# Two-layer hybrid transformer: HGRN and window attention, full attention, gated FFNs

A Trainium2 kernel in Tile, and a series of changes to it. Each change is traced through the code, then its result is given.

The kernel runs 512 tokens of width 1024 through an even layer (a recurrent HGRN branch and window attention), an odd layer (attention with a relative bias, causal by blocks of 64 tokens) and a gated feed-forward block after each. Weights stream in as units of up to 1024 columns through `prep`, which splits each into a high and a low F32R part, and `mm3` sums three matmul products into one PSUM bank. The eight PSUM banks are divided by tag: three `mm`, one `po`, two `s` and two `t`. `project_out` projects back to the model width, applies the norms, adds to the residual tiles `h` and prepares the transposed input of the next block. Python generators in `self.bg` interleave projections with attention, and the framework derives the semaphore waits and slot releases that the data needs from the tiles that each instruction reads and writes.

## The inputs

The reference program's inputs, by name, type and shape:

~~~text
x: float32 [1, 512, 1024]
even_w_in: float32 [1, 1024, 2816]
even_w_out: float32 [1, 1024, 1024]
even_sinks: float32 [1, 8]
hgrn_lb_logits: float32 [2, 512]
hgrn_norm_w: float32 [1, 512]
odd_w_in: float32 [1, 1024, 3072]
odd_w_out: float32 [1, 1024, 1024]
odd_rel_bias: float32 [1, 16, 257]
ffn_w_up: float32 [2, 1024, 5632]
ffn_conv_w: float32 [2, 3, 2816]
ffn_conv_b: float32 [2, 2816]
ffn_w_down: float32 [2, 2816, 1024]
norm_w: float32 [2, 4, 1024]
~~~

## The kernel

This version passes the check below.

~~~python
from collections import deque
from contextlib import ExitStack
import numpy as np
import concourse.bass as bass
import concourse.bacc as bacc
import concourse.tile as tile
from concourse import mybir
from concourse.bass_utils import run_bass_kernel_spmd
from concourse.masks import make_identity
F32 = mybir.dt.float32
F32R = mybir.dt.float32r
BF16 = mybir.dt.bfloat16
I32 = mybir.dt.int32
AF = mybir.ActivationFunctionType
ALU = mybir.AluOpType
PSUM = bass.MemoryType.PSUM
P = 128
T = 512
NT = T // P
D = 1024
KD = D // P
DFF = 2816
NPAIR = DFF // P
HALVES = 2
PH = NPAIR // HALVES
EPS = 1e-6
NEG = -1e30
UW = 1024
LAG = 4
HB = 32
HALF = (slice(0, 64), slice(64, 128))
TOK = [slice(t * P, (t + 1) * P) for t in range(NT)]
FH = [slice(0, 512), slice(512, 1024)]
A, B = slice(0, 256), slice(256, 512)
FULL = slice(0, 512)
K_OUT = ((0, 2), (2, 4), (4, 6), (6, 8))
K_DOWN = ((0, 2), (2, 4), (4, 6), (6, 8), (8, 10), (10, 11))
RSQRT_SEED = float(0x5F3759DF - (1 << 22) - (1 << 30))
def _unit_list():
    units = []
    def qa(c):
        return np.concatenate([np.arange(c * 64, c * 64 + 64), np.arange((c + 4) * 64, (c + 4) * 64 + 64)])
    r = np.arange
    def panel(name, ks, c0):
        for k in ks:
            units.append((name, k, r(c0, c0 + 512)))
    def chunk(name, cols):
        units.append((name, (0, 8), cols))
    panel("ein", K_OUT, 1792)
    for h in range(4):
        chunk("ein", r(1280 + 128 * h, 1408 + 128 * h))
        chunk("ein", r(768 + 128 * h, 896 + 128 * h))
    chunk("ein", r(512, 640))
    chunk("ein", r(640, 768))
    for c in range(4):
        chunk("ein", qa(c))
    for h in range(4):
        chunk("ein", r(2304 + 128 * h, 2432 + 128 * h))
    for f in range(2):
        panel("eout", K_OUT, 512 * f)
    def ffn(layer):
        for s in range(HALVES):
            for c in range(s * PH, (s + 1) * PH):
                chunk(f"up{layer}", r(128 * c, 128 * c + 128))
                chunk(f"up{layer}", r(DFF + 128 * c, DFF + 128 * c + 128))
            for f in range(2):
                panel(f"down{layer}", [(s * PH + a, s * PH + b) for a, b in K_DOWN], 512 * f)
    ffn(0)
    panel("oin", K_OUT, 2048)
    for hp in range(8):
        if hp == 5:
            panel("oin", K_OUT, 2560)
        chunk("oin", r(128 * hp, 128 * hp + 128))
        chunk("oin", r(1024 + 128 * hp, 1152 + 128 * hp))
    for f in range(2):
        panel("oout", K_OUT, 512 * f)
    ffn(1)
    return units
UNITS = _unit_list()
POOL_LO = {[u[0] for u in UNITS].index(name) + j
           for name, js in (("up0", (2, 3, 4)), ("oin", (1,)), ("up1", (2, 3, 4))) for j in js}
UNIT_W = [(k1 - k0) * len(cols) for _, (k0, k1), cols in UNITS]
UNIT_OFF = np.concatenate([[0], np.cumsum(UNIT_W)])
PC_CW = 0
PC_CB = PC_CW + 2 * 3 * NPAIR
PC_LB = PC_CB + 2 * NPAIR
PC_SINK = PC_LB + 2 * 4
PC_GN = PC_SINK + 8
PC_N = PC_GN + 4
LINE = 32
PT_W = -(-PC_N // LINE) * LINE
PR_W = 257 + LINE - 1
PR_W -= PR_W % LINE
CC_COS, CC_SIN, CC_AM, CC_HM = 0, 512, 1024, 1280
CC_N = 1408
def _consts():
    c = np.zeros((P, CC_N), np.float32)
    half = 32
    inv = np.float32(10000.0) ** (-np.arange(0, 64, 2, dtype=np.float32) / np.float32(64))
    ang = np.arange(T, dtype=np.float32)[:, None] * inv[None, :].astype(np.float32)
    cos, sin = np.cos(ang).astype(np.float32).T, np.sin(ang).astype(np.float32).T
    for b in range(4):
        c[b * half:(b + 1) * half, CC_COS:CC_COS + T] = cos
        c[b * half:(b + 1) * half, CC_SIN:CC_SIN + T] = -sin if b % 2 == 0 else sin
    c[0:64, CC_AM + 192:CC_AM + 256] = NEG
    c[64:128, CC_AM:CC_AM + 64] = NEG
    m, l = np.arange(P)[:, None], np.arange(P)[None, :]
    c[:, CC_HM:CC_HM + P] = ((m // HB == l // HB) & (l >= m)).astype(np.float32)
    return c
class Net:
    def __init__(self, ctx, tc, x, w, par, nw, cst, relb, out):
        self.tc, self.nc = tc, tc.nc
        self.x, self.w, self.par, self.nw, self.cst, self.relb, self.out = x, w, par, nw, cst, relb, out
        pool = lambda name, bufs, **kw: ctx.enter_context(tc.tile_pool(name=name, bufs=bufs, **kw))
        self.cp = pool("cp", 1)
        self.hp = pool("hp", 1)
        self.xp = pool("xp", 1)
        self.yp = pool("yp", 4)
        self.wp = pool("wp", 5)
        self.sp = pool("sp", 2)
        self.pp = pool("pp", 2, space=PSUM)
        self.ui = 0
        self.bi = 0
        self.prepped = {}
        self.bg = deque()
        self.done = set()
    def later(self, name, steps):
        self.bg.append((name, steps))
    def step(self):
        while self.bg:
            name, steps = self.bg[0]
            went = next(steps, None)
            if went is not None:
                return went
            self.bg.popleft()
            self.done.add(name)
        return False
    def fill(self, n):
        for _ in range(n):
            self.step()
    @staticmethod
    def amid(steps, n, do):
        for i, went in enumerate(steps):
            yield went
            if i == n - 1:
                do()
    def need(self, name):
        while name not in self.done and self.step():
            pass
    def prep(self, i):
        if i in self.prepped or i >= len(UNITS):
            return
        nc, n = self.nc, UNIT_W[i]
        raw = self.wp.tile([P, UW], F32, tag="raw", bufs=3, name=f"wr{i}")
        hi = self.wp.tile([P, UW], F32R, tag="hi", name=f"wh{i}")
        lo = self.wp.tile([P, UW], F32R, tag="lo", name=f"wl{i}")
        o = int(UNIT_OFF[i]) * P
        nc.sync.dma_start(raw[:, :n], self.w[o:o + n * P].rearrange("(p n) -> p n", p=P))
        nc.scalar.copy(hi[:, :n], raw[:, :n])
        (nc.gpsimd if i in POOL_LO else nc.vector).tensor_sub(lo[:, :n], raw[:, :n], hi[:, :n].bitcast(F32))
        self.prepped[i] = (hi, lo)
    def unit(self, ahead=2):
        i = self.ui
        self.ui += 1
        for q in range(i, i + 1 + ahead):
            self.prep(q)
        hi, lo = self.prepped.pop(i)
        nk = UNITS[i][1][1] - UNITS[i][1][0]
        shp = lambda t: t[:, :UNIT_W[i]].rearrange("p (k n) -> p k n", k=nk)
        return shp(hi), shp(lo)
    def bank(self, tag, bufs):
        return self.pp.tile([P, T], F32, tag=tag, bufs=bufs, name=f"ps_{tag}")
    def bank6(self):
        self.bi += 1
        i = self.bi % 6
        return self.bank("s", 2) if i >= 4 else self.bank("po", 1) if i == 3 else self.bank("mm", 3)
    def bank4(self):
        self.bi += 1
        return self.bank("po", 1) if self.bi % 4 == 0 else self.bank("mm", 3)
    def mm3(self, ps, a, b, start, stop, skip=False):
        mm = self.nc.tensor.matmul
        mm(ps, a[0], b[0], start=start, stop=False, skip_group_check=skip)
        mm(ps, a[0], b[1], start=False, stop=False, skip_group_check=skip)
        mm(ps, a[1], b[0], start=False, stop=stop, skip_group_check=skip)
    def feat(self, xs, take, bank=None):
        ps = bank() if bank else self.bank("mm", 3)
        u = self.unit()
        for k in range(KD):
            self.mm3(ps, (u[0][:, k, :], u[1][:, k, :]), xs[k], k == 0, k == KD - 1)
            if k == KD - 1:
                take(ps)
            yield True
    def tok(self, ps, xs, us, t, first, last, ks=None):
        rows = {k: (u, k - k0) for (k0, k1), u in us for k in range(k0, k1)}
        rows = [(k, *rows[k]) for k in (ks or rows)]
        for i, (k, u, j) in enumerate(rows):
            while xs[k] is None:
                yield False
            x = tuple(a[:, TOK[t]] for a in xs[k])
            self.mm3(ps, x, (u[0][:, j, :], u[1][:, j, :]), first and i == 0, last and i == len(rows) - 1)
            yield True
    @staticmethod
    def run_all(steps):
        for _ in steps:
            pass
    def split(self, src, hi, lo, scale=None):
        nc = self.nc
        if scale is None:
            nc.scalar.copy(hi, src)
            nc.vector.tensor_sub(lo, src, hi.bitcast(F32))
        else:
            nc.scalar.activation(hi, src, AF.Identity, scale=scale)
            nc.vector.scalar_tensor_tensor(lo, src, scale, hi.bitcast(F32), op0=ALU.mult, op1=ALU.subtract)
    def small(self, n, name):
        return self.sp.tile([P, n], F32, tag=f"s{n}", bufs=16 if n == 1 else 8, name=name)
    def rsqrt(self, nv, n=1):
        v = self.nc.vector
        y, t = self.small(n, "rs"), self.small(n, "rt")
        v.tensor_scalar(y.bitcast(I32), nv.bitcast(I32), -0.5, RSQRT_SEED, op0=ALU.mult, op1=ALU.add)
        for _ in range(3):
            if n == 1:
                v.tensor_scalar(t, y, y, nv, op0=ALU.mult, op1=ALU.mult)
                v.tensor_scalar(y, t, 1.5, y, op0=ALU.add, op1=ALU.mult)
            else:
                v.tensor_mul(t, y, nv)
                v.tensor_mul(t, t, y)
                v.scalar_tensor_tensor(y, t, 1.5, y, op0=ALU.add, op1=ALU.mult)
        return y
    def wide(self, name):
        return self.sp.tile([P, D], F32, tag="wide", bufs=3, name=name)
    def norm_row(self, layer, i):
        w = self.sp.tile([P, D], F32, tag="nw", bufs=2, name=f"nw{layer}{i}")
        self.nc.sync.dma_start(w, self.nw[layer, i].partition_broadcast(P))
        return w
    def square_sum(self, src):
        j = self.sp.tile([P, D], BF16, tag="junk", bufs=1, name="junk")[:, :src.shape[1]]
        s = self.small(1, "ss")
        self.nc.scalar.activation(j, src, AF.Square, accum_out=s)
        return s
    def half_var(self, s, add):
        nv = self.small(1, "nv")
        self.nc.vector.tensor_scalar(nv, s, -0.5 / D, add, op0=ALU.mult, op1=ALU.add)
        return nv
    def new_x(self):
        xh = self.xp.tile([P, KD, T], F32R, tag="xh", name="xh")
        xl = self.xp.tile([P, KD, T], F32R, tag="xl", name="xl")
        return xh, xl
    def pre_norm(self, t, src, w, x, first=False):
        nc = self.nc
        s = self.square_sum(src)
        hw = self.wide("hw")
        if first:
            r = self.rsqrt(self.half_var(s, -0.5 * EPS))
            nc.vector.scalar_tensor_tensor(hw, src, r, w, op0=ALU.mult, op1=ALU.mult)
        else:
            nc.gpsimd.tensor_mul(hw, src, w)
            r = self.rsqrt(self.half_var(s, -0.5 * EPS))
            for f in FH:
                nc.scalar.mul(hw[:, f], hw[:, f], r)
        def turn():
            for a in range(2):
                ps = self.bank("t", 2)
                for k in range(4):
                    nc.tensor.transpose(ps[:, TOK[k]], hw[:, (4 * a + k) * P:(4 * a + k + 1) * P], self.ident)
                at = lambda z: z[:, 4 * a:4 * a + 4, TOK[t]]
                p3 = ps.rearrange("p (k n) -> p k n", n=P)
                nc.scalar.copy(at(x[0]), p3)
                nc.vector.tensor_sub(at(x[1]), p3, at(x[0]).bitcast(F32))
        return turn
    def chunks(self, x):
        return [(x[0][:, k, :], x[1][:, k, :]) for k in range(KD)]
    def start(self):
        nc = self.nc
        self.ident = self.cp.tile([P, P], F32, name="ident")
        zeros = self.hp.tile([P, D], F32, tag="h3", name="zeros").bitcast(BF16)[:, :T]
        self.pt = self.cp.tile([P, PT_W], F32, name="pt")[:, :PC_N]
        nc.vector.memset(zeros, 0.0)
        make_identity(nc, self.ident)
        warm = self.small(1, "warm")
        nc.vector.memset(warm, 0.0)
        nc.scalar.activation(warm, warm, AF.Exp)
        ps = self.bank("s", 2)
        def warm_up(n):
            for _ in range(n):
                nc.tensor.matmul(ps, zeros[:, 0:P], zeros, start=True, stop=True)
        warm_up(17)
        x = self.new_x()
        src = [self.yp.tile([P, D], F32, tag="y", name=f"x{t}") for t in range(NT)]
        load = lambda t: nc.sync.dma_start(src[t], self.x[TOK[t], :])
        load(0)
        w = self.norm_row(0, 0)
        load(1)
        for i in range(NT):
            self.prep(i)
        load(2)
        load(3)
        nc.sync.dma_start(self.pt, self.par)
        self.turns = [None] * NT
        for t in range(NT):
            self.turns[t] = self.pre_norm(t, src[t], w, x, t == 0)
            if t == 0:
                self.turn(0)
                warm_up(3)
        return self.chunks(x)
    def turn(self, t):
        f, self.turns[t] = self.turns[t], None
        if f:
            f()
    def project_out(self, xs, groups, prev, load, layer, wi, nlayer, nni, ready=None, order=None):
        nc = self.nc
        last = nlayer is None
        rows = lambda: (self.norm_row(layer, wi), None if last else self.norm_row(nlayer, nni))
        wy, wn = (None, None) if ready else rows()
        nx = None if last else self.new_x()
        if load:
            self.h = []
            for t in range(NT):
                h = self.hp.tile([P, D], F32, tag=f"h{t}", name=f"h{t}")
                nc.sync.dma_start(h, self.x[TOK[t], :])
                self.h.append(h)
        yw, s0 = [None] * NT, [None] * NT
        def take(t, f, ps):
            if f == 0:
                yw[t] = prev[t] if prev else self.yp.tile([P, D], F32, tag="y", name=f"y{t}")
            if prev is None:
                s = self.square_sum(ps)
                nc.vector.tensor_mul(yw[t][:, FH[f]], ps, wy[:, FH[f]])
            else:
                z = yw[t][:, FH[f]]
                nc.vector.tensor_add(z, ps, z)
                s = self.square_sum(z)
                nc.gpsimd.tensor_mul(z, z, wy[:, FH[f]])
            if f == 0:
                s0[t] = self.half_var(s, -0.5 * EPS)
            return s
        def finish(t, ps):
            s = take(t, 1, ps)
            r = self.rsqrt(self.half_var(s, s0[t]))
            h = self.h[t]
            if last:
                for f, q in zip(FH, (nc.sync, nc.scalar)):
                    nc.vector.scalar_tensor_tensor(h[:, f], yw[t][:, f], r, h[:, f], op0=ALU.mult, op1=ALU.add)
                    q.dma_start(self.out[TOK[t], f], h[:, f])
            else:
                nc.vector.scalar_tensor_tensor(h, yw[t], r, h, op0=ALU.mult, op1=ALU.add)
                self.turns[t] = self.pre_norm(t, h, wn, nx)
        ng = len(groups)
        if ready:
            us, pss = [], []
            def first():
                us.extend((ks, self.unit(ahead=0)) for ks in groups)
                for t in range(NT - 1):
                    pss.append(self.bank("mm", 3))
                    yield from self.tok(pss[t], xs, us, t, True, False, order[:-1])
            self.later("first", first())
            ready()
            self.need("first")
            wy, wn = rows()
            pss.append(self.bank("s", 2))
            self.run_all(self.tok(pss[-1], xs, us, NT - 1, True, False, order[:-1]))
            for t in range(NT):
                self.run_all(self.tok(pss[t], xs, us, t, False, True, order[-1:]))
                take(t, 0, pss[t])
            self.bi = 0
        else:
            pss = [self.bank4() for _ in range(NT)]
            for g, ks in enumerate(groups):
                u = self.unit()
                for t in range(NT):
                    self.run_all(self.tok(pss[t], xs, [(ks, u)], t, g == 0, g == ng - 1))
            for t in range(NT):
                take(t, 0, pss[t])
        pss = [self.bank4() for _ in range(NT)]
        nf = ng - 4
        for g, ks in enumerate(groups[:nf]):
            u = self.unit()
            for t in range(NT):
                self.run_all(self.tok(pss[t], xs, [(ks, u)], t, g == 0, False))
        us = [(ks, self.unit(ahead=0)) for ks in groups[nf:]]
        self.turns = [None] * NT
        for t in range(NT):
            for i, _ in enumerate(self.tok(pss[t], xs, us, t, nf == 0, True)):
                if i == LAG and t >= 2:
                    self.turn(t - 2)
            finish(t, pss[t])
        return None if last else self.chunks(nx)
    def value_panel(self, xs, dst):
        us = [(ks, self.unit(ahead=0)) for ks in K_OUT]
        for t in range(NT):
            self.turn(t)
            ps = self.bank("mm", 3)
            for i, _ in enumerate(self.tok(ps, xs, us, t, True, True)):
                if i == LAG and t < NT - 1:
                    self.turn(t + 1)
                if i == KD - 1:
                    self.nc.scalar.copy(dst[t], ps)
                yield True
    def even(self, xs):
        nc, tc = self.nc, self.tc
        with tc.tile_pool(name="ev", bufs=2) as ep:
            tl = lambda tag, name, bufs, dt=F32: ep.tile([P, T], dt, tag=tag, bufs=bufs, name=name)
            mx_tile = lambda i: tuple(ep.tile([P, T], F32R, tag="mix", bufs=16, name=f"m{x_}{i}") for x_ in "hl")
            cst = ep.tile([P, CC_N], F32, tag="cst", bufs=1, name="cst")
            sz, dd = (ep.tile([P, T], F32, tag=x_, bufs=1, name=x_) for x_ in ("sz", "dd"))
            nc.gpsimd.memset(sz, 0.0)
            nc.gpsimd.memset(dd, 0.0)
            fixed = ep.tile([P, 2 * LINE], F32, tag="fix", bufs=1, name="fix")
            taken = [0]
            def fix(n):
                taken[0] += n
                return fixed[:, taken[0] - n:taken[0]]
            lg = self.pt[:, PC_LB:PC_LB + 8]
            mx, e0, e1 = fix(4), fix(4), fix(4)
            nc.vector.tensor_max(mx, lg[:, 0:4], lg[:, 4:8])
            nc.vector.tensor_sub(e0, lg[:, 0:4], mx)
            nc.vector.tensor_sub(e1, lg[:, 4:8], mx)
            nc.scalar.activation(e0, e0, AF.Exp)
            nc.scalar.activation(e1, e1, AF.Exp)
            nc.vector.tensor_add(mx, e0, e1)
            nc.vector.reciprocal(mx, mx)
            c0, c1 = fix(4), fix(4)
            nc.vector.tensor_mul(c0, e0, mx)
            nc.vector.tensor_scalar(c1, c0, -0.5, 0.5, op0=ALU.mult, op1=ALU.add)
            nc.vector.tensor_scalar(c0, c0, 0.5, 0.5, op0=ALU.mult, op1=ALU.add)
            sink, nsink, hgn = self.pt[:, PC_SINK:PC_SINK + 8], fix(8), fix(4)
            nc.vector.tensor_scalar_mul(nsink, sink, -1.0)
            nc.vector.tensor_scalar_mul(hgn, self.pt[:, PC_GN:PC_GN + 4], 0.5)
            ibt = [self.yp.tile([P, D], F32, tag="y", name=f"ib{i}") for i in range(2)]
            ib = [ibt[t // 2][:, FH[t % 2]] for t in range(NT)]
            self.run_all(self.value_panel(xs, ib))
            nc.sync.dma_start(cst, self.cst)
            obt = [self.yp.tile([P, D], F32, tag="y", name=f"ob{i}") for i in range(2)]
            ob = [obt[h // 2][:, FH[h % 2]] for h in range(4)]
            mix = [None] * 8
            blk = lambda t: t.rearrange("p (b n) -> p b n", n=HB)
            quad = lambda t: t.rearrange("p (t b n) -> p t b n", b=P // HB, n=HB)
            def scaled(out, src, by, engine=nc.gpsimd):
                engine.tensor_mul(out, src, by.unsqueeze(3).to_broadcast(list(src.shape)))
            tabs = [ep.tile([P, NT, 16], F32, tag=f"tab{i}", bufs=1, name=f"tab{i}") for i in range(2)]
            for tab in tabs:
                nc.gpsimd.memset(tab, 1.0)
            def hgrn_in(h):
                ht = lambda i: self.hp.tile([P, D], F32, tag=f"h{i}", name=f"hg{h}{i}")
                h0, h1 = ht(2 * (h % 2)), ht(2 * (h % 2) + 1)
                f2, kk, F, kd = h0[:, FH[0]], h0[:, FH[1]], h1[:, FH[0]], h1[:, FH[1]]
                qd = tl("qd", "qd", 2)
                k2, q2 = (kk[:, z].rearrange("p (t b n) -> p t b n", b=2, n=HB) for z in (A, B))
                def forget(ps):
                    nc.scalar.activation(f2, ps, AF.Tanh, scale=0.5)
                    nc.vector.tensor_scalar(f2, f2, c1[:, h:h + 1], c0[:, h:h + 1], op0=ALU.mult, op1=ALU.add)
                    nc.gpsimd.tensor_scalar(kk, f2, -1.0, 1.0, op0=ALU.mult, op1=ALU.add)
                    nc.vector.tensor_copy(dd[:, ::HB], f2[:, ::HB])
                    nc.vector.memset(f2[:, ::HB], 0.0)
                    nc.vector.tensor_tensor_scan(F, f2, dd, 0.0, op0=ALU.mult, op1=ALU.add)
                    nc.vector.reciprocal(kd, F)
                    nc.vector.tensor_mul(kd, kd, kk)
                    nc.gpsimd.tensor_mul(blk(f2), blk(kd), blk(F)[:, :, HB - 1:].to_broadcast([P, T // HB, HB]))
                    tab = tabs[h % 2]
                    nc.vector.tensor_copy(tab[:, :, 1::4], quad(F)[:, :, :, HB - 1])
                    nc.vector.tensor_mul(tab[:, :, 2:13:10], tab[:, :, 1:14:12], tab[:, :, 5:10:4])
                    nc.vector.tensor_mul(tab[:, :, 3:12:8], tab[:, :, 2:13:10], tab[:, :, 9:4:-4])
                    nc.vector.tensor_mul(tab[:, :, 15], tab[:, :, 3], tab[:, :, 13])
                    scaled(k2, quad(f2)[:, :, 0:2], tab[:, :, 5:7])
                def query(ps):
                    nc.vector.tensor_mul(qd, ps, F)
                    scaled(q2, quad(qd)[:, :, 2:4], tabs[h % 2][:, :, 8:10], nc.vector)
                    scaled(quad(F), quad(f2), tabs[h % 2][:, :, 11:15])
                yield from self.feat(xs, forget)
                yield from self.feat(xs, query)
                heads[h] = (f2, kk, q2, F, kd, qd)
            heads = [None] * 4
            def hgrn(h):
                self.need(f"hg{h}")
                self.fill(8)
                ke, keT, q2, kt, kd, qd = heads[h]
                tab = tabs[h % 2]
                intra = self.bank("t", 2)
                for t in range(NT):
                    nc.tensor.matmul(intra[:, TOK[t]], kd[:, TOK[t]], qd[:, TOK[t]], start=True, stop=True)
                far = self.bank("s", 2)
                for t in range(NT):
                    o = t * P
                    nc.tensor.matmul(far[:, o:o + 64], ke[:, TOK[t]], quad(qd)[:, t, 1::2], start=True, stop=True)
                    nc.tensor.matmul(far[:, o + 64:o + P], keT[:, 64 * t:64 * t + P], q2[:, t], start=True, stop=True)
                nc.vector.copy_predicated(sz.rearrange("p (t n) -> p t n", n=P),
                                          cst[:, CC_HM:CC_HM + P].bitcast(I32).unsqueeze(1).to_broadcast([P, NT, P]),
                                          intra.rearrange("p (t n) -> p t n", n=P))
                scaled(quad(kd), quad(qd), tab[:, :, 0:4])
                s4, f4 = quad(sz), quad(far)
                nc.scalar.copy(s4[0:32, :, 1], f4[0:32, :, 0])
                nc.scalar.copy(s4[64:96, :, 3], f4[64:96, :, 1])
                nc.vector.tensor_copy(s4[0:64, :, 2:4], f4[0:64, :, 2:4])
                self.fill(3)
                ps = self.bank("t", 2)
                for t in range(NT - 1):
                    nc.tensor.transpose(ps[:, TOK[t]], kt[:, TOK[t]], self.ident)
                nc.scalar.copy(keT[:, 0:(NT - 1) * P], ps[:, 0:(NT - 1) * P])
                self.fill(2)
                po, pu = self.bank("po", 1), self.bank("s", 2)
                for t in range(NT - 1):
                    nc.tensor.matmul(pu[:, TOK[t]], keT[:, TOK[t]], ib[t][:, TOK[h]], start=True, stop=True)
                S = []
                for t in range(NT - 1):
                    S.append(ep.tile([P, P], F32, tag="S", bufs=3, name="S"))
                    if t == 0:
                        nc.vector.tensor_copy(S[0], pu[:, TOK[0]])
                    else:
                        nc.vector.scalar_tensor_tensor(S[t], S[t - 1], tab[:, t, 15:16], pu[:, TOK[t]],
                                                       op0=ALU.mult, op1=ALU.add)
                self.fill(2)
                for t in range(NT):
                    nc.tensor.matmul(po[:, TOK[t]], sz[:, TOK[t]], ib[t][:, TOK[h]], start=True, stop=t == 0)
                    if t:
                        nc.tensor.matmul(po[:, TOK[t]], kd[:, TOK[t]], S[t - 1], start=False, stop=True)
                ss, nv = self.small(4, "hs"), self.small(4, "hv")
                for t in range(NT):
                    j = self.sp.tile([P, D], BF16, tag="junk", bufs=1, name="junk")[:, 0:P]
                    nc.scalar.activation(j, po[:, TOK[t]], AF.Square, accum_out=ss[:, t:t + 1])
                nc.vector.tensor_scalar(nv, ss, -0.5 / P, -0.5 * EPS, op0=ALU.mult, op1=ALU.add)
                rs = self.rsqrt(nv, 4)
                for t in range(NT):
                    nc.scalar.activation(ob[h][:, TOK[t]], po[:, TOK[t]], AF.Copy, scale=rs[:, t:t + 1])
            rot = {}
            kls = self.low_keys("kl")
            def rope(name, scale):
                def turn(ps):
                    w = self.wide("rope")
                    raw, sw = w[:, FH[0]], w[:, FH[1]]
                    nc.scalar.mul(raw, ps, scale)
                    for b in range(4):
                        nc.sync.dma_start(sw[32 * b:32 * b + 32], raw[32 * (b ^ 1):32 * (b ^ 1) + 32])
                    nc.vector.tensor_mul(raw, raw, cst[:, CC_COS:CC_COS + T])
                    nc.gpsimd.tensor_mul(sw, sw, cst[:, CC_SIN:CC_SIN + T])
                    nc.vector.tensor_add(raw, raw, sw)
                    if scale == 1.0:
                        rot[name] = self.key_operands(raw, [tl(f"k{i}", f"k{i}", 1, F32R) for i in range(2)] + kls)
                    else:
                        rot[name] = [tl("q", f"{name}{g}", 3, F32R) for g in range(2)]
                        self.query_operands(raw, rot[name])
                return self.feat(xs, turn)
            va = tl("va", "va", 1)
            vf = []
            def values(ps):
                vf.append(self.wide("vf")[:, FH[0]])
                nc.scalar.copy(vf[0], ps)
            def turn_v():
                pt = self.bank("t", 2)
                for t in range(NT):
                    nc.tensor.transpose(pt[:, TOK[t]], vf[0][:, TOK[t]], self.ident)
                nc.scalar.copy(va, pt)
            am = cst[:, CC_AM:CC_AM + 256]
            pTs = {}
            def score(c, g, i):
                hh = c + 4 * g
                k0 = max(0, i - 1)
                n = (i + 1 - k0) * P
                ps = self.bank("s", 2)
                q, k = rot[f"qa{c}"][g], rot["ka"]
                keys = slice(k0 * P, k0 * P + 256)
                nc.tensor.matmul(ps[:, :256], q[:, TOK[i]], k[g][:, keys], start=True, stop=False)
                nc.tensor.matmul(ps[:, :256], q[:, TOK[i]], k[2 + g][:, keys], start=False, stop=True)
                px = ep.tile([P, PR_W], F32, tag="pr", bufs=4, name="pr")[:, :n + 1]
                p_ = px[:, :n]
                m, nm, den = (self.small(1, x_) for x_ in ("m", "nm", "den"))
                nc.gpsimd.tensor_copy(px[:, n:], sink[:, hh:hh + 1])
                nc.vector.tensor_tensor_reduce(p_, ps[:, :n], am[:, 256 - n:], 1.0, NEG, ALU.add, ALU.max, m)
                nc.vector.scalar_tensor_tensor(nm, m, -1.0, nsink[:, hh:hh + 1], op0=ALU.mult, op1=ALU.min)
                nc.scalar.activation(px, px, AF.Exp, bias=nm, accum_out=den)
                nc.vector.reciprocal(den, den)
                nc.vector.tensor_scalar_mul(p_, p_, den)
                return p_
            def turn_p(c, g, i, p_):
                if i == 0:
                    pTs[c, g] = self.wide("pT")
                k0 = max(0, i - 1)
                pt = self.bank("t", 2)
                for j in range(k0, i + 1):
                    nc.tensor.transpose(pt[:, TOK[j - k0]], p_[:, TOK[j - k0]], self.ident)
                n = (i + 1 - k0) * P
                nc.any.tensor_copy(pTs[c, g][:, (k0 + i) * P:(k0 + i) * P + n], pt[:, :n])
            def weigh(c):
                po, pT = self.bank("po", 1), [pTs.pop((c, g)) for g in range(2)]
                for j in range(NT):
                    n = min(256, T - j * P)
                    for g, rows in enumerate(HALF):
                        nc.tensor.matmul(po[rows, j * P:j * P + n], va[:, j * P + 64 * g:j * P + 64 * g + 64],
                                         pT[g][:, j * 256:j * 256 + n], start=j == 0, stop=j == 3, skip_group_check=True)
                mix[c] = mx_tile(c)
                self.split(po, *mix[c])
            def gate(h):
                def turn(ps):
                    sl = tl("g", "sl", 1)
                    nc.scalar.activation(sl, ps, AF.Tanh, scale=0.5)
                    nc.vector.scalar_tensor_tensor(sl, sl, 1.0, ps, op0=ALU.add, op1=ALU.mult)
                    pt = self.bank("t", 2)
                    for t in range(NT):
                        nc.tensor.transpose(pt[:, TOK[t]], ob[h][:, TOK[t]], self.ident)
                    nc.vector.tensor_mul(sl, sl, pt)
                    mix[4 + h] = mx_tile(4 + h)
                    self.split(sl, *mix[4 + h], hgn[:, h:h + 1])
                return self.feat(xs, turn)
            for h in range(4):
                self.later(f"hg{h}", hgrn_in(h))
            self.later("ka", rope("ka", 1.0))
            self.later("va", self.feat(xs, values))
            self.later("qa0", self.amid(rope("qa0", 0.125), KD // 2, turn_v))
            for c in range(1, 4):
                self.later(f"qa{c}", rope(f"qa{c}", 0.125))
            for h in range(4):
                self.later(f"gate{h}", gate(h))
            for h in range(4):
                hgrn(h)
            def attention():
                work = [(c, g, i) for c in range(4) for g in range(2) for i in range(NT)]
                self.need("qa0")
                self.chain(work, score, turn_p, weigh, lambda w: self.need(f"qa{w[0]}"), lambda w: 2)
                self.need("gate3")
            return self.project_out(mix, K_OUT, None, True, 0, 1, 0, 2, attention, (0, 1, 4, 5, 6, 7, 2, 3))
    def query_operands(self, src, q, scale=None, view=lambda t: t):
        nc = self.nc
        for g, (own, other) in enumerate((HALF, HALF[::-1])):
            if scale is None:
                nc.scalar.copy(view(q[g][own]), src[own])
                nc.vector.tensor_sub(view(q[g][other]), src[own], view(q[g][own].bitcast(F32)))
            else:
                nc.scalar.mul(view(q[g][own]), src[own], scale)
                nc.vector.scalar_tensor_tensor(view(q[g][other]), src[own], scale, view(q[g][own].bitcast(F32)),
                                               op0=ALU.mult, op1=ALU.subtract)
    def key_operands(self, src, k):
        nc = self.nc
        for g, (own, other) in enumerate((HALF, HALF[::-1])):
            nc.scalar.copy(k[g][own], src[own])
            nc.vector.tensor_sub(k[2 + g][own], src[own], k[g][own].bitcast(F32))
            nc.vector.tensor_copy(k[g][other], k[g][own].bitcast(F32))
        return k
    def low_keys(self, name):
        kl = self.sp.tile([P, D], F32R, tag="nw", bufs=2, name=name)
        for g in range(2):
            self.nc.gpsimd.memset(kl[HALF[1 - g], FH[g]].bitcast(F32), 0.0)
        return [kl[:, f] for f in FH]
    def chain(self, work, score, turn, weigh, need, steps):
        probs = {}
        for n in range(len(work) + 4):
            if n < len(work):
                need(work[n])
                probs[n] = score(*work[n])
            k = steps(work[min(n, len(work) - 1)])
            self.fill(k // 2)
            if 0 <= n - 4 < len(work) and work[n - 4][1:] == (1, NT - 1):
                weigh(work[n - 4][0])
            if 0 <= n - 3 < len(work):
                turn(*work[n - 3], probs.pop(n - 3))
            self.fill(k - k // 2)
    def odd(self, xs):
        nc, tc = self.nc, self.tc
        with tc.tile_pool(name="od", bufs=2) as op:
            v = [self.yp.tile([P, D], F32, tag="y", name=f"v{t}") for t in range(NT)]
            self.run_all(self.value_panel(xs, [v[t][:, FH[0]] for t in range(NT)]))
            mix = [None] * 8
            r3 = lambda t: t.rearrange("p (t n) -> p t n", n=P)
            rev = lambda t: r3(t)[:, :, ::-1]
            po_ = [0, 512, 1024, 1536]
            qk, pTs, prs = {}, {}, {}
            kls = [self.low_keys(f"kl{i}") for i in range(2)]
            def project(hp):
                q, k = ([op.tile([P, T], F32R, tag=x_, bufs=n, name=f"{x_}{g}") for g in range(2)]
                        for x_, n in (("q", 4), ("k", 3)))
                k += kls[hp % 2]
                yield from self.feat(xs, lambda ps: self.query_operands(r3(ps), q, 0.125, rev))
                yield from self.feat(xs, lambda ps: self.key_operands(ps, k))
                assert hp < 2 or (hp - 2, 1, NT - 1) in scored
                qk[hp] = (q, k)
            scored = set()
            def score(hp, g, i):
                scored.add((hp, g, i))
                q, k = qk[hp]
                hh = 2 * hp + g
                if i == 0:
                    bt = op.tile([P, T], F32, tag="bt", bufs=2, name="bt")
                    nc.sync.dma_start(bt, bass.AP(tensor=self.relb.tensor, offset=self.relb.offset + hh * 639,
                                                  ap=[[1, P], [1, T]]))
                    nc.gpsimd.memset(bt[64:128, 448:512], NEG)
                    bts[0] = bt
                if i % 2 == 0:
                    prs[0] = self.wide("pr")
                n = (i + 1) * P
                w = max(n, 256)
                ps = self.bank("s", 2)
                nc.tensor.matmul(ps[:, :w], q[g][:, TOK[i]], k[g][:, :w], start=True, stop=False)
                nc.tensor.matmul(ps[:, :w], q[g][:, TOK[i]], k[2 + g][:, :w], start=False, stop=True)
                p_ = prs[0][:, FH[i % 2]][:, :n]
                m, den = self.small(1, "m"), self.small(1, "den")
                nc.vector.tensor_tensor_reduce(p_, ps[:, :n], bts[0][:, T - n:], 1.0, NEG, ALU.add, ALU.max, m)
                nc.vector.tensor_scalar_mul(m, m, -1.0)
                nc.scalar.activation(p_, p_, AF.Exp, bias=m, accum_out=den)
                nc.vector.reciprocal(den, den)
                nc.vector.tensor_scalar_mul(p_, p_, den)
                return p_
            bts = {}
            def turn_p(hp, g, i, p_):
                if i == 0:
                    pTs[hp, g] = op.tile([P, 13 * P], F32, tag="pT", bufs=2, name="pT")
                pt = self.bank("t", 2)
                for j in range(i + 1):
                    nc.tensor.transpose(pt[:, TOK[j]], p_[:, TOK[j]], self.ident)
                p3 = pTs[hp, g].rearrange("p (b n) -> p b n", n=P)
                nc.scalar.copy(p3[:, i:4 * i + 1:3], pt[:, :(i + 1) * P].rearrange("p (b n) -> p b n", n=P))
            def weigh(hp):
                if hp >= 4:
                    self.need("v1")
                po, pT = self.bank("po", 1), [pTs.pop((hp, g)) for g in range(2)]
                for j in range(NT):
                    for g, rows in enumerate(HALF):
                        o = 128 * hp + 64 * g
                        nc.tensor.matmul(po[rows, j * P:], v[j][:, o:o + 64], pT[g][:, po_[j]:po_[j] + T - j * P],
                                         start=j == 0, stop=j == 3, skip_group_check=True)
                mh, ml = (op.tile([P, T], F32R, tag=x_, bufs=8, name=f"{x_}{hp}") for x_ in ("mh", "ml"))
                nc.scalar.copy(r3(mh), rev(po))
                nc.vector.tensor_sub(r3(ml), rev(po), r3(mh.bitcast(F32)))
                mix[hp] = (mh, ml)
            for hp in range(8):
                if hp == 5:
                    self.later("v1", self.value_panel(xs, [v[t][:, FH[1]] for t in range(NT)]))
                self.later(f"qk{hp}", project(hp))
            def attention():
                work = [(hp, g, i) for hp in range(8) for g in range(2) for i in range(NT)]
                self.chain(work, score, turn_p, weigh, lambda w: self.need(f"qk{w[0]}"), lambda w: 2 + w[2] % 2)
            return self.project_out(mix, K_OUT, None, False, 1, 1, 1, 2, attention, range(8))
    def ffn(self, layer, xs, nxt):
        nc, tc = self.nc, self.tc
        with tc.tile_pool(name=f"ff{layer}", bufs=2) as fp:
            cw = lambda j, c: self.pt[:, PC_CW + (layer * 3 + j) * NPAIR + c:PC_CW + (layer * 3 + j) * NPAIR + c + 1]
            cb = lambda c: self.pt[:, PC_CB + layer * NPAIR + c:PC_CB + layer * NPAIR + c + 1]
            act = [None] * NPAIR
            def activate(c, pu, pv):
                g, a = (fp.tile([P, T], F32, tag=x_, name=x_) for x_ in ("g", "a"))
                nc.scalar.activation(g, pu, AF.Identity, scale=cw(2, c), bias=cb(c))
                nc.vector.scalar_tensor_tensor(g[:, 1:], pu[:, :T - 1], cw(1, c), g[:, 1:], op0=ALU.mult, op1=ALU.add)
                nc.vector.scalar_tensor_tensor(g[:, 2:], pu[:, :T - 2], cw(0, c), g[:, 2:], op0=ALU.mult, op1=ALU.add)
                nc.scalar.activation(g, g, AF.Gelu)
                nc.vector.tensor_mul(a, pv, g)
                ah, al = (fp.tile([P, T], F32R, tag=x_, bufs=PH + 2, name=f"{x_}{c}") for x_ in ("ah", "al"))
                self.split(a, ah, al)
                act[c] = (ah, al)
            y = None
            for s in range(HALVES):
                c0 = s * PH
                if s == 0:
                    held = [(c, [(self.bank6(), self.unit(ahead=0)) for _ in range(2)]) for c in range(2)]
                    self.turn(0)
                    self.turn(1)
                    for hf in (A, B):
                        if hf is B:
                            self.turn(2)
                            self.turn(3)
                        for i, (wi, xi) in enumerate(((0, 0), (1, 0), (0, 1))):
                            for n, (ps, u) in enumerate(z for _, uv in held for z in uv):
                                if hf is A and (i, n) == (1, 2):
                                    self.turn(2)
                                for k in range(KD):
                                    nc.tensor.matmul(ps[:, hf], u[wi][:, k, :], xs[k][xi][:, hf], start=i == k == 0,
                                                     stop=i == 2 and k == KD - 1, skip_group_check=True)
                    for c, uv in held:
                        activate(c, uv[0][0], uv[1][0])
                    c0 = 2
                for c in range(c0, (s + 1) * PH):
                    pss = []
                    for _ in range(2):
                        self.run_all(self.feat(xs, pss.append, self.bank6))
                    activate(c, *pss)
                if s == 0:
                    y = [self.yp.tile([P, D], F32, tag="y", name=f"y{t}") for t in range(NT)]
                    for f in range(2):
                        pss = [self.bank4() for _ in range(NT)]
                        for g, ks in enumerate(K_DOWN):
                            u = self.unit()
                            for t in range(NT):
                                self.run_all(self.tok(pss[t], act, [(ks, u)], t, g == 0, g == len(K_DOWN) - 1))
                        for t in range(NT):
                            nc.scalar.copy(y[t][:, FH[f]], pss[t])
            return self.project_out(act[PH:], K_DOWN, y, False, layer, 3, *nxt)
    def run(self):
        xs = self.start()
        xs = self.even(xs)
        xs = self.ffn(0, xs, (1, 0))
        xs = self.odd(xs)
        self.ffn(1, xs, (None, None))
def _pack(a):
    mats = {"ein": a["even_w_in"][0], "eout": a["even_w_out"][0], "oin": a["odd_w_in"][0], "oout": a["odd_w_out"][0]}
    for l in range(2):
        mats[f"up{l}"], mats[f"down{l}"] = a["ffn_w_up"][l], a["ffn_w_down"][l]
    perm = np.concatenate([np.concatenate([np.arange(c * 64, c * 64 + 64), np.arange((c + 4) * 64, (c + 4) * 64 + 64)])
                           for c in range(4)] + [np.arange(512, 1024)])
    mats["eout"] = mats["eout"][perm]
    w = np.empty(int(UNIT_OFF[-1]) * P, np.float32)
    for i, (name, (k0, k1), cols) in enumerate(UNITS):
        blk = mats[name][k0 * P:k1 * P][:, cols].reshape(k1 - k0, P, len(cols))
        w[UNIT_OFF[i] * P:UNIT_OFF[i + 1] * P] = blk.transpose(1, 0, 2).reshape(-1)
    par = np.empty((P, PC_N), np.float32)
    par[:, PC_CW:PC_CB] = a["ffn_conv_w"].reshape(2 * 3 * NPAIR, P).T
    par[:, PC_CB:PC_LB] = a["ffn_conv_b"].reshape(2 * NPAIR, P).T
    par[:, PC_LB:PC_SINK] = a["hgrn_lb_logits"].reshape(2 * 4, P).T
    par[:, PC_SINK:PC_GN] = np.broadcast_to(a["even_sinks"].reshape(1, 8), (P, 8))
    par[:, PC_GN:] = a["hgrn_norm_w"].reshape(4, P).T
    tab = a["odd_rel_bias"][0]
    relb = np.concatenate([np.repeat(tab[:, 256:257], 384, 1), tab[:, 255:0:-1]], 1)
    c = np.ascontiguousarray
    return {"x": c(a["x"][0]), "w": w, "par": par, "nw": c(a["norm_w"]), "cst": _consts(), "relb": c(relb)}
def kernel(**inputs):
    ins = _pack({k: np.asarray(v) for k, v in inputs.items()})
    nc = bacc.Bacc("TRN2", target_bir_lowering=False, num_devices=1)
    args = {n: nc.dram_tensor(f"in_{n}", v.shape, mybir.dt.from_np(v.dtype), kind="ExternalInput").ap()
            for n, v in ins.items()}
    out = nc.dram_tensor("out_0", (T, D), F32, kind="ExternalOutput").ap()
    with tile.TileContext(nc) as tc:
        with ExitStack() as ctx:
            Net(ctx, tc, args["x"], args["w"], args["par"], args["nw"], args["cst"], args["relb"], out).run()
    r = run_bass_kernel_spmd(nc, [{f"in_{n}": v for n, v in ins.items()}], core_ids=[0])
    return np.asarray(r.results[0]["out_0"]).reshape(1, T, D)
~~~

## The check

Each version is built for the chip and then run in the instruction-level simulator with its race detector on. The run must end, and the outputs must be finite and agree with the reference within bounds. A version can fail by a data race (a PSUM bank conflict among them), a semaphore race, a deadlock, NaN or inf, wrong values, a read of memory that it has not written, or a refusal by the build. The simulator fills memory that was never written with NaN and refuses most reads of bytes that still belong to an earlier tile. Tile gives a tile its slot at its first write; tiles of one tag take their slots in the order in which the code first writes them, while other ready work may be reordered; a deadlock over slots is found when the kernel is built.

## Change 1, to the kernel above

This one passes the check and is taken as given; a later change starts from it.

~~~diff
--- before.py
+++ after.py
@@ -273,12 +273,14 @@
         nc = self.nc
         self.ident = self.cp.tile([P, P], F32, name="ident")
         zeros = self.hp.tile([P, D], F32, tag="h3", name="zeros").bitcast(BF16)[:, :T]
-        self.pt = self.cp.tile([P, PT_W], F32, name="pt")[:, :PC_N]
+        self.pt = self.cp.tile([P, PT_W], F32, name="pt")
+        self.pt, self.eps = self.pt[:, :PC_N], self.pt[:, PC_N:PC_N + 1]
         nc.vector.memset(zeros, 0.0)
+        nc.vector.memset(self.eps, EPS)
         make_identity(nc, self.ident)
         warm = self.small(1, "warm")
         nc.vector.memset(warm, 0.0)
-        nc.scalar.activation(warm, warm, AF.Exp)
+        nc.scalar.activation(warm, warm, AF.Sqrt)
         ps = self.bank("s", 2)
         def warm_up(n):
             for _ in range(n):
~~~

## Change 2, to the kernel above

~~~diff
--- before.py
+++ after.py
@@ -770,8 +770,14 @@
                     activate(c, *pss)
                 if s == 0:
                     y = [self.yp.tile([P, D], F32, tag="y", name=f"y{t}") for t in range(NT)]
+                    keep = []
                     for f in range(2):
-                        pss = [self.bank4() for _ in range(NT)]
+                        pss = [self.bank4() for _ in range(NT - 1)]
+                        if nxt[0] is None:
+                            keep.append(self.bank("t", 2))
+                            pss.append(keep[f])
+                        else:
+                            pss.append(self.bank4())
                         for g, ks in enumerate(K_DOWN):
                             u = self.unit()
                             for t in range(NT):
~~~

The change takes the fourth bank of each first-half down pass in the last layer from tag `t` instead of from `bank4`, and records it in `keep`. Two things are to be checked: whether both `t` slots are free of earlier `turn` tiles when these matmuls first write them, and whether the shifted `self.bi` rotation still gives every later `bank4` call a slot that gets released.

In layer 1 the earlier tiles of tag `t` come from `turn`, two for each token tile, and the last two belong to `self.turn(3)`. Each is read by `nc.scalar.copy(at(x[0]), p3)` and the `tensor_sub` after it. Those writes fill `xs`, which the `B` half of the held matmuls reads; `activate` follows from them, and the down matmuls read `act`. Both `t` slots are therefore released before `keep[0]` and `keep[1]` are first written. `nc.scalar.copy(y[t][:, FH[f]], pss[t])` still runs for four tiles and so reads both `keep` banks.

`self.bi` is 4 when layer 1's `ffn` begins and 26 after 22 `bank6` calls. The two passes draw 27 to 29 (`mm`, `po`, `mm`) and 30 to 32 (`mm`, `mm`, `po`). The second half's 22 calls end at 54, and `project_out` draws 55 to 58 and 59 to 62, each with one multiple of 4. Every set holds at most three `mm` and one `po`, and the reads that free the preceding set are issued before the next set is written.

Verdict: it passes the check.

Result: the version passed the check.

## Change 3, on top of change 2

~~~diff
--- before.py
+++ after.py
@@ -177,6 +177,8 @@
     def bank4(self):
         self.bi += 1
         return self.bank("po", 1) if self.bi % 4 == 0 else self.bank("mm", 3)
+    def banks(self, keep):
+        return [self.bank4() for _ in range(NT - len(keep))] + list(keep)
     def mm3(self, ps, a, b, start, stop, skip=False):
         mm = self.nc.tensor.matmul
         mm(ps, a[0], b[0], start=start, stop=False, skip_group_check=skip)
@@ -306,7 +308,8 @@
         f, self.turns[t] = self.turns[t], None
         if f:
             f()
-    def project_out(self, xs, groups, prev, load, layer, wi, nlayer, nni, ready=None, order=None):
+    def project_out(self, xs, groups, prev, load, layer, wi, nlayer, nni, ready=None, order=None,
+                    keep=()):
         nc = self.nc
         last = nlayer is None
         rows = lambda: (self.norm_row(layer, wi), None if last else self.norm_row(nlayer, nni))
@@ -322,7 +325,7 @@
         def take(t, f, ps):
             if f == 0:
                 yw[t] = prev[t] if prev else self.yp.tile([P, D], F32, tag="y", name=f"y{t}")
-            if prev is None:
+            if prev is None or keep and t == NT - 1:
                 s = self.square_sum(ps)
                 nc.vector.tensor_mul(yw[t][:, FH[f]], ps, wy[:, FH[f]])
             else:
@@ -339,7 +342,12 @@
             h = self.h[t]
             if last:
                 for f, q in zip(FH, (nc.sync, nc.scalar)):
-                    nc.vector.scalar_tensor_tensor(h[:, f], yw[t][:, f], r, h[:, f], op0=ALU.mult, op1=ALU.add)
+                    z = yw[t][:, f]
+                    if t == NT - 2:
+                        nc.gpsimd.tensor_scalar_mul(z, z, r)
+                        nc.gpsimd.tensor_add(h[:, f], z, h[:, f])
+                    else:
+                        nc.vector.scalar_tensor_tensor(h[:, f], z, r, h[:, f], op0=ALU.mult, op1=ALU.add)
                     q.dma_start(self.out[TOK[t], f], h[:, f])
             else:
                 nc.vector.scalar_tensor_tensor(h, yw[t], r, h, op0=ALU.mult, op1=ALU.add)
@@ -363,19 +371,19 @@
                 take(t, 0, pss[t])
             self.bi = 0
         else:
-            pss = [self.bank4() for _ in range(NT)]
+            pss = self.banks(keep[:1])
             for g, ks in enumerate(groups):
                 u = self.unit()
                 for t in range(NT):
-                    self.run_all(self.tok(pss[t], xs, [(ks, u)], t, g == 0, g == ng - 1))
+                    self.run_all(self.tok(pss[t], xs, [(ks, u)], t, g == 0 and pss[t] not in keep, g == ng - 1))
             for t in range(NT):
                 take(t, 0, pss[t])
-        pss = [self.bank4() for _ in range(NT)]
+        pss = self.banks(keep[1:])
         nf = ng - 4
         for g, ks in enumerate(groups[:nf]):
             u = self.unit()
             for t in range(NT):
-                self.run_all(self.tok(pss[t], xs, [(ks, u)], t, g == 0, False))
+                self.run_all(self.tok(pss[t], xs, [(ks, u)], t, g == 0 and pss[t] not in keep, False))
         us = [(ks, self.unit(ahead=0)) for ks in groups[nf:]]
         self.turns = [None] * NT
         for t in range(NT):
@@ -781,10 +789,11 @@
                         for g, ks in enumerate(K_DOWN):
                             u = self.unit()
                             for t in range(NT):
-                                self.run_all(self.tok(pss[t], act, [(ks, u)], t, g == 0, g == len(K_DOWN) - 1))
-                        for t in range(NT):
+                                self.run_all(self.tok(pss[t], act, [(ks, u)], t, g == 0,
+                                                      g == len(K_DOWN) - 1 and pss[t] not in keep))
+                        for t in range(NT - len(keep[:1])):
                             nc.scalar.copy(y[t][:, FH[f]], pss[t])
-            return self.project_out(act[PH:], K_DOWN, y, False, layer, 3, *nxt)
+            return self.project_out(act[PH:], K_DOWN, y, False, layer, 3, *nxt, keep=keep)
     def run(self):
         xs = self.start()
         xs = self.even(xs)
~~~

The change lets `project_out` continue the last layer's `keep` banks for the last token tile, and does one token tile's final update as two GpSimd instructions per half. Two things are to be checked: whether each `keep` bank holds its first-half sum untouched until the `start=False` matmuls add to it, and whether `yw[NT - 1]`, no longer filled by `nc.scalar.copy`, is written before every read.

Each `keep` bank is 512 fp32 columns, one whole 2 KiB bank. Its first matmul has `start=True`, and the five later groups of the pass add; `pss[t] not in keep` keeps `stop` off. The second half's 22 `bank6` calls use `mm`, `po` and `s`, and all four `turns` have run, so tag `t` gets no other tile. `banks(keep[:1])` and `banks(keep[1:])` put the banks at index 3, where `g == 0 and pss[t] not in keep` leaves `start` false. The written bits are still set, so the second-half products add to the first.

The scalar copies fill `y[0]` to `y[2]`. `yw[3]` is `prev[3]`, and `keep and t == NT - 1` sends tile 3 to the branch that reads only `ps` and `wy`. `take(3, 0, ...)` writes columns 0 to 511 and `take(3, 1, ...)` in `finish` writes 512 to 1023, both before the final update reads them. For tile 2 the GpSimd pair computes `z`·`r` and adds `h`, on SBUF operands only.

Verdict: it passes the check.

Result: the version passed the check.

## Change 4, on top of change 3

~~~diff
--- before.py
+++ after.py
@@ -371,7 +371,7 @@
                 take(t, 0, pss[t])
             self.bi = 0
         else:
-            pss = self.banks(keep[:1])
+            pss = [self.bank4() for _ in range(NT)]
             for g, ks in enumerate(groups):
                 u = self.unit()
                 for t in range(NT):
~~~

The change makes the first pass of `project_out` draw all four banks from `bank4` again instead of calling `self.banks(keep[:1])`. Two things are to be checked: whether the first-half sum in `keep[0]` still reaches `yw[NT - 1][:, FH[0]]`, and whether four `bank4` draws find released `mm` and `po` slots.

In the first half of layer 1, pass `f == 0` accumulates token tile 3 in `keep[0]` over six groups, which is 11 of the 22 chunks of 128 rows. The copy loop runs over `range(NT - len(keep[:1]))`, which is tiles 0 to 2, so `keep[0]` is the only holder of tile 3's sum for columns 0 to 511. The first pass of `project_out` now fills `pss` with four fresh `bank4` tiles. `pss[3]` is not in `keep`, so `g == 0` gives `start=True` there, and it collects the other 11 chunks alone. `take(3, 0, pss[3])` has `keep and t == NT - 1` true and writes `ps` times `wy` without adding `y[3]`. Half of the contraction never reaches `yw[3][:, FH[0]]`.

The slots themselves suffice. `self.bi` draws 55 to 58 as `mm`, `po`, `mm`, `mm`, then 59 to 61 as `mm`, `po`, `mm`; earlier tiles there are read by `activate` or `take`.

The square sum of that half is short as well, so `r` is wrong, and all 1024 columns of tokens 384 to 511 come out wrong.

Verdict: it gives wrong values.

Result: the version gave wrong values.

~~~text
output 0 (1, 512, 1024): relative error 1.166e-01 (under 2e-2 is asked for); farthest at (0, 411, 323): -1.976210117340088 for 1.369600772857666
~~~

## Change 5, on top of change 1

~~~diff
--- before.py
+++ after.py
@@ -241,6 +241,16 @@
         nv = self.small(1, "nv")
         self.nc.vector.tensor_scalar(nv, s, -0.5 / D, add, op0=ALU.mult, op1=ALU.add)
         return nv
+    def root(self, s, first=None):
+        v = self.nc.vector
+        nv0, ms0 = first or (-0.5 * EPS, self.eps)
+        nv, q, y, t = (self.small(1, x_) for x_ in ("nv", "rq", "rs", "rt"))
+        self.nc.scalar.activation(q, s, AF.Sqrt, scale=1.0 / D, bias=ms0)
+        v.tensor_scalar(nv, s, -0.5 / D, nv0, op0=ALU.mult, op1=ALU.add)
+        v.reciprocal(y, q)
+        v.tensor_scalar(t, y, y, nv, op0=ALU.mult, op1=ALU.mult)
+        v.tensor_scalar(y, t, 1.5, y, op0=ALU.add, op1=ALU.mult)
+        return y
     def new_x(self):
         xh = self.xp.tile([P, KD, T], F32R, tag="xh", name="xh")
         xl = self.xp.tile([P, KD, T], F32R, tag="xl", name="xl")
@@ -250,11 +260,11 @@
         s = self.square_sum(src)
         hw = self.wide("hw")
         if first:
-            r = self.rsqrt(self.half_var(s, -0.5 * EPS))
+            r = self.root(s)
             nc.vector.scalar_tensor_tensor(hw, src, r, w, op0=ALU.mult, op1=ALU.mult)
         else:
             nc.gpsimd.tensor_mul(hw, src, w)
-            r = self.rsqrt(self.half_var(s, -0.5 * EPS))
+            r = self.root(s)
             for f in FH:
                 nc.scalar.mul(hw[:, f], hw[:, f], r)
         def turn():
@@ -332,12 +342,15 @@
                 nc.vector.tensor_add(z, ps, z)
                 s = self.square_sum(z)
                 nc.gpsimd.tensor_mul(z, z, wy[:, FH[f]])
+            if f == 0 and t == 0:
+                nc.scalar.activation(self.small(1, "warm"), s, AF.Sqrt)
             if f == 0:
-                s0[t] = self.half_var(s, -0.5 * EPS)
+                s0[t] = self.half_var(s, -0.5 * EPS), self.small(1, "ms")
+                nc.vector.tensor_scalar_mul(s0[t][1], s0[t][0], -2.0)
             return s
         def finish(t, ps):
             s = take(t, 1, ps)
-            r = self.rsqrt(self.half_var(s, s0[t]))
+            r = self.root(s, s0[t])
             h = self.h[t]
             if last:
                 for f, q in zip(FH, (nc.sync, nc.scalar)):
~~~

The change adds `root`, a Sqrt activation with reciprocal and one Newton step, and uses it in `pre_norm` and `finish`, with `take` storing a pair in `s0[t]`. Two things are to be checked: whether the stored pair gives `root` the bias and addend that its formula needs, and whether the sixteen `s1` slots suffice for the small tiles alive across `take`, `finish` and `pre_norm`.

`take` with `f == 0` stores nv0 = -(s_A/1024 + EPS)/2 and `ms` = -2·nv0 = s_A/1024 + EPS, where s_A is the first half's square sum. `finish` calls `self.root(s, s0[t])`, and the non-empty pair makes `first or ...` choose it. The Sqrt activation adds `ms` to s_B/1024, so `q` is the root of (s_A + s_B)/1024 + EPS. `nv` becomes minus half of that sum, and the step `y`·(1.5 + `y`·`y`·`nv`) refines 1/`q`. In `pre_norm` the defaults give the same formula with `self.eps`, which `start` sets by memset.

Four pairs hold 8 of the 16 `s1` slots when `finish(0)` begins; each `ss` is done after its `half_var`, and `warm` after its Sqrt. `finish` adds `ss`, `nv`, `rq`, `rs` and `rt`, which makes 13. The update of `h` reads `rs` before `pre_norm` starts, and pair 0 is then released, so the five tiles of `pre_norm` stand beside 6. Later token tiles hold fewer pairs. A waiting first write therefore depends only on readers already issued.

Verdict: it passes the check.

Result: the version passed the check.

## Change 6, on top of change 5

~~~diff
--- before.py
+++ after.py
@@ -264,7 +264,7 @@
             nc.vector.scalar_tensor_tensor(hw, src, r, w, op0=ALU.mult, op1=ALU.mult)
         else:
             nc.gpsimd.tensor_mul(hw, src, w)
-            r = self.root(s)
+            r = self.rsqrt(self.half_var(s, -0.5 * EPS))
             for f in FH:
                 nc.scalar.mul(hw[:, f], hw[:, f], r)
         def turn():
~~~

The change returns the non-first branch of `pre_norm` to `rsqrt` of `half_var`, while its first branch and `finish` keep `root`. Two things are to be checked: whether each caller passes `half_var` and `root` arguments of the form they take, `s0[t]` included, and whether the mixed `s1` tiles of `root` and `rsqrt` are released in time for later first writes.

`half_var` is called from two places. `take` passes `-0.5 * EPS`, and the non-first branch of `pre_norm` passes the same float, so its second scalar is a constant in both. `root` is called as `self.root(s)` in the first branch, where the float `nv0` and the tile `self.eps` are chosen, and as `self.root(s, s0[t])` in `finish`, where the pair from `take` unpacks into `nv0` and `ms0`. `rsqrt` receives the [P, 1] tile of minus half the mean square plus EPS. It forms its seed from those bits and takes three Newton steps, so `r` in `pre_norm` is the reciprocal root.

For `s1` there are 16 slots. The four pairs hold 8, and `finish` adds `ss`, `nv`, `rq`, `rs` and `rt`, which makes 13. Once the update of `h` has read `rs`, pair `t` is done, and `pre_norm` needs `ss`, `nv`, `rs` and `rt`: 4 beside at most 6. `nc.scalar.mul` on the two halves is the last reader of that `rs`. No first write waits for a tile whose reader comes later.

Verdict: it passes the check.

Result: the version passed the check.
